# A change to a kernel

A Trainium2 kernel in Tile for eight cores. Each change is traced through the code before it is run; then its result is given, and at the end why.

## The inputs

From the reference program:

~~~python
D_MODEL = 1024
BATCH = 1
SEQ = 256
DEPTH = 1
CHUNK = 64
N_ATTN_HEADS = 8
HEAD_DIM = 64
D_ATTN = N_ATTN_HEADS * HEAD_DIM
LEFT_CHUNKS = 8
BAND = (LEFT_CHUNKS + 1) * CHUNK
REL_MAX = 128
REL_MIN = -(CHUNK - 1)
N_REL = REL_MAX - REL_MIN + 1
D_CONV = D_MODEL - D_ATTN
CONV_WIDTH = 31
D_MIX = D_ATTN + D_CONV
D_IN_COLS = 3 * D_ATTN + 2 * D_CONV
N_EXPERTS = 32
TOP_K = 4
D_EXPERT = D_MODEL
SWIGLU_ALPHA = 1.702
SWIGLU_LIMIT = 7.0
RMS_EPS = 1e-5
LN_EPS = 1e-5
kernel_name = "hymba_conformer_chunkattn_moe_block"
_drawn_inputs = setup_float32
def setup_float32(seed: int = 0) -> dict:
    key = jax.random.key(0)
    ks = jax.random.split(key, 20)
    f32 = jnp.float32
    L = DEPTH
    def nrm(k, shape, scale):
        return scale * jax.random.normal(k, shape, f32)
    return {
        "x": nrm(ks[0], (BATCH, SEQ, D_MODEL), 1.0),
        "norm_mix_g": 1.0 + nrm(ks[1], (L, D_MODEL), 0.02),
        "w_in": nrm(ks[2], (L, D_MODEL, D_IN_COLS), D_MODEL ** -0.5),
        "conv_dw_w": nrm(ks[3], (L, CONV_WIDTH, D_CONV), CONV_WIDTH ** -0.5),
        "conv_dw_b": nrm(ks[4], (L, D_CONV), 0.02),
        "conv_ln_g": 1.0 + nrm(ks[5], (L, D_CONV), 0.02),
        "conv_ln_b": nrm(ks[6], (L, D_CONV), 0.02),
        "rel_bias": nrm(ks[7], (L, N_ATTN_HEADS, N_REL), 0.1),
        "w_out": nrm(ks[8], (L, D_MIX, D_MODEL), D_MIX ** -0.5),
        "norm_ffn_g": 1.0 + nrm(ks[9], (L, D_MODEL), 0.02),
        "router_w": nrm(ks[10], (L, D_MODEL, N_EXPERTS), D_MODEL ** -0.5),
        "router_b": nrm(ks[11], (L, N_EXPERTS), 0.01),
        "exp_w_gate": nrm(ks[12], (L, N_EXPERTS, D_MODEL, D_EXPERT), D_MODEL ** -0.5),
        "exp_b_gate": nrm(ks[13], (L, N_EXPERTS, D_EXPERT), 0.02),
        "exp_w_up": nrm(ks[14], (L, N_EXPERTS, D_MODEL, D_EXPERT), D_MODEL ** -0.5),
        "exp_b_up": nrm(ks[15], (L, N_EXPERTS, D_EXPERT), 0.02),
        "exp_w_down": nrm(ks[16], (L, N_EXPERTS, D_EXPERT, D_MODEL), D_EXPERT ** -0.5),
        "exp_b_down": nrm(ks[17], (L, N_EXPERTS, D_MODEL), 0.02),
        "norm_final_g": 1.0 + nrm(ks[18], (D_MODEL,), 0.02),
    }
def setup_float32(seed=0):
    import zlib
    import numpy as np
    out = dict(_drawn_inputs(seed))
    spreads = {}
    factors = {'exp_b_gate': 6.565, 'exp_b_up': 8.0, 'exp_b_down': 6.317, 'norm_final_g': 2.904}
    for name, (base, spread) in spreads.items():
        noise = np.random.default_rng([zlib.crc32(name.encode()), seed]).standard_normal(out[name].shape)
        drawn = base * np.exp(spread * noise) if base else spread * noise
        out[name] = __import__('jax').numpy.asarray(drawn.astype(out[name].dtype))
    for name, factor in factors.items():
        out[name] = (out[name] * factor).astype(out[name].dtype)
    return out
def setup_inputs():
    return {k: jnp.asarray(v).astype(jnp.bfloat16) for k, v in setup_float32(0).items()}
~~~

## The kernel

This version passes the check below.

~~~python
import concourse.bass as bass
import concourse.tile as tile
from concourse import mybir
ACT = mybir.ActivationFunctionType
OP = mybir.AluOpType
AX = mybir.AxisListType
BF = mybir.dt.bfloat16
F32 = mybir.dt.float32
F16 = mybir.dt.float16
GROUPS = [list(range(8))]
ALL = ("core_a", "core_b", "hbm")
CAP = 64
NE = 4
LIM = 7.0
def input_shard_spec():
    return {
        "conv_dw_w": (None, None, ALL),
        "conv_dw_b": (None, ALL),
        "conv_ln_g": (None, ALL),
        "conv_ln_b": (None, ALL),
        "rel_bias": (None, ALL, None),
        "exp_w_gate": (None, ALL, None, None),
        "exp_b_gate": (None, ALL, None),
        "exp_w_up": (None, ALL, None, None),
        "exp_b_up": (None, ALL, None),
        "exp_w_down": (None, ALL, None, None),
    }
def kernel(tc: tile.TileContext, ins: dict, outs: list) -> None:
    nc = tc.nc
    out = outs[0]
    pe, dve, act, pool, sp = nc.tensor, nc.vector, nc.scalar, nc.gpsimd, nc.sync
    from contextlib import ExitStack
    with ExitStack() as stack:
        cst = stack.enter_context(tc.sbuf_pool(name="cst", bufs=1))
        wrk = stack.enter_context(tc.sbuf_pool(name="wrk", bufs=1))
        c4 = stack.enter_context(tc.sbuf_pool(name="c4", bufs=5))
        wp = stack.enter_context(tc.sbuf_pool(name="wp", bufs=8))
        ps = stack.enter_context(tc.psum_pool(name="ps", bufs=1))
        dr = stack.enter_context(tc.tile_pool(name="dr", bufs=1, space=bass.MemoryType.DRAM))
        def bank(k, dt=F32, name=None):
            return ps.tile([128, 512 if dt == F32 else 1024], dt, tag=f"b{k}", name=name or f"bank{k}")
        def big(name, dt=BF):
            return c4.tile([128, 2112], dt, tag="c4", name=name)
        pid = nc.partition_id()
        xt_ = big("xt")
        xt = xt_[:, 0:2048].rearrange("p (t f) -> p t f", t=2)
        for t, eng in ((0, sp), (1, act)):
            eng.dma_start(out=xt[:, t, :], in_=ins["x"][0, t * 128:(t + 1) * 128, :])
        Ed = dr.tile([1, 512], BF, name="Ed")
        sp.dma_start(out=Ed[0:1, 0:192], in_=ins["rel_bias"][0, 0:1, :])
        sp.dma_start(out=Ed[0:1, 192:320].unsqueeze(2), in_=ins["rel_bias"][0, 0:1, 191:192].unsqueeze(1).to_broadcast([1, 128, 1]))
        w_in = ins["w_in"][0].rearrange("(k p) (b c) -> p k b c", p=128, b=5)
        wi = wrk.tile([128, 8, 5, 64], BF, tag="p5", name="wi")
        gm = wrk.tile([8, 128], BF, name="gm")
        act.dma_start(out=gm[:], in_=ins["norm_mix_g"][0:1, :].rearrange("o (k p) -> (o k) p", p=128))
        for b, eng in ((4, act), (3, sp), (1, act), (0, sp), (2, sp)):
            eng.dma_start(out=wi[:, :, b, :], in_=w_in[:, :, b, bass.ds(pid * 64, 64)])
        Bm = wrk.tile([128, 256], BF, name="Bm")
        rb_ = ins["rel_bias"][0, 0:1, :]
        def toeplitz(src, off, rows, cols):
            return bass.AP(src.tensor, src.offset + off, [[1, rows], [1, cols]])
        cw = wrk.tile([31, 2, 64], BF, name="cw")
        act.dma_start(out=cw[:, 0, :], in_=ins["conv_dw_w"][0])
        act.dma_start(out=cw[:, 1, :], in_=ins["conv_dw_w"][0])
        row = wrk.tile([1, 2432], BF, name="row")
        R_FG, R_NG, R_LG, R_LB, R_RB, R_CB = 0, 1024, 2048, 2112, 2176, 2208
        sp.dma_start(out=Bm[64:128, 0:128], in_=toeplitz(rb_, 0, 64, 128))
        sp.dma_start(out=Bm[0:64, 64:128], in_=toeplitz(rb_, 0, 64, 64))
        sp.dma_start(out=row[0:1, R_LG:R_LG + 64], in_=ins["conv_ln_g"][0:1, :])
        sp.dma_start(out=row[0:1, R_LB:R_LB + 64], in_=ins["conv_ln_b"][0:1, :])
        sp.dma_start(out=row[0:1, R_CB:R_CB + 64], in_=ins["conv_dw_b"][0:1, :])
        wo = wrk.tile([128, 1024], BF, tag="p2d", name="wo")
        sp.dma_start(out=wo[0:64, :], in_=ins["w_out"][0, bass.ds(pid * 64, 64), :])
        sp.dma_start(out=wo[64:128, :], in_=ins["w_out"][0, bass.ds(pid * 64 + 512, 64), :])
        ident = cst.tile([128, 128], BF, name="ident")
        identh = cst.tile([128, 128], F16, name="identh")
        identf = cst.tile([128, 128], F32, name="identf")
        onesf = cst.tile([128, 128], F32, name="onesf")
        onesb = cst.tile([128, 128], BF, name="onesb")
        dve.memset(onesf[:], 1.0)
        dve.memset(onesb[:], 1.0)
        pool.affine_select(out=identh[:], in_=onesb[:], compare_op=OP.is_equal, fill=0.0, base=0, pattern=[[-1, 128]], channel_multiplier=1)
        dve.tensor_copy(out=ident[:], in_=identh[:])
        dve.tensor_copy(out=identf[:], in_=identh[:])
        neghalf = cst.tile([128, 2], F32, name="neghalf")
        dve.memset(neghalf[:], -0.5)
        bg = wrk.tile([128, 128], BF, name="bg")
        bu = wrk.tile([128, 128], BF, name="bu")
        dve.memset(bg[:], 0.0)
        dve.memset(bu[:], 0.0)
        dve.memset(Bm[0:64, 0:64], -1.0e30)
        eap = Ed[0:1, 0:320]
        pool.dma_start(out=Bm[:, 128:256], in_=toeplitz(eap, 64, 128, 128))
        rwb = wrk.tile([128, 4, 64], BF, name="rwb")
        pool.dma_start(out=row[0:1, R_FG:R_FG + 1024], in_=ins["norm_ffn_g"][0:1, :])
        pool.dma_start(out=row[0:1, R_NG:R_NG + 1024], in_=ins["norm_final_g"].rearrange("(o f) -> o f", o=1))
        pool.dma_start(out=row[0:1, R_RB:R_RB + 32], in_=ins["router_b"][0:1, :])
        rwv = ins["router_w"][0].rearrange("(j m h) e -> m j (h e)", j=4, h=2)
        pool.dma_start(out=rwb[:], in_=rwv)
        flip = cst.tile([128, 128], BF, name="flip")
        pool.affine_select(out=flip[:], in_=onesb[:], compare_op=OP.is_equal, fill=0.0, base=-127, pattern=[[1, 128]], channel_multiplier=1)
        xL = wrk.tile([128, 256], BF, name="xL")
        xtok = ins["x"][0].rearrange("(t s a) f -> s t a f", t=2, a=16)
        bdn = wrk.tile([32, 1024], BF, tag="p2e", name="bdn")
        def late_loads():
            yield lambda: sp.dma_start(out=bdn[:], in_=ins["exp_b_down"][0])
            yield lambda: sp.dma_start(out=bg[0:32, :], in_=ins["exp_b_gate"][0].rearrange("e (f p) -> (e f) p", p=128))
            yield lambda: sp.dma_start(out=bu[0:32, :], in_=ins["exp_b_up"][0].rearrange("e (f p) -> (e f) p", p=128))
            for j in range(4):
                for t in range(2):
                    yield lambda j=j, t=t: sp.dma_start(
                        out=xL[32 * j + 16 * t:32 * j + 16 * t + 16, :],
                        in_=xtok[bass.ds(pid, 1), t, :, j * 256:(j + 1) * 256].rearrange("s a f -> (s a) f"),
                    )
        W = {}
        stream = []
        late = late_loads()
        def load_w(kind, e, cols=False):
            t = wp.tile([128, 8, 1024], BF, tag="w", name=f"w_{kind}{e}")
            src = ins[{"g": "exp_w_gate", "u": "exp_w_up", "d": "exp_w_down"}[kind]][0, e]
            src = src.rearrange("(k p) f -> p k f", p=128)
            for i in range(4):
                if cols:
                    d = sp.dma_start(out=t[:, :, i * 256:(i + 1) * 256], in_=src[:, :, i * 256:(i + 1) * 256])
                else:
                    d = sp.dma_start(out=t[:, i * 2:(i + 1) * 2, :], in_=src[:, i * 2:(i + 1) * 2, :])
                if len(stream) >= 3:
                    tc.add_manual_dep(d.ins, stream[-3].ins.name, mybir.DependencyInfo(mybir.DependencyClass.Sync, mybir.DependencyReason.DATA), reason="pace the stream")
                stream.append(d)
                nxt = next(late, None)
                if nxt:
                    nxt()
            W[kind, e] = t
        ORDER = [("g", 0), ("u", 0), ("g", 1), ("u", 1), ("d", 0), ("g", 2), ("u", 2), ("d", 1), ("g", 3), ("u", 3), ("d", 2), ("d", 3)]
        for kind, e in ORDER:
            load_w(kind, e, cols=(kind, e) == ("d", 3))
        utri = cst.tile([128, 128], BF, name="utri")
        pool.affine_select(out=utri[:], in_=onesb[:], compare_op=OP.is_gt, fill=0.0, base=0, pattern=[[1, 128]], channel_multiplier=-1)
        iotac = cst.tile([128, CAP], F32, name="iotac")
        pool.iota(iotac[:], pattern=[[1, CAP]], base=0, channel_multiplier=0, allow_small_or_imprecise_dtypes=True)
        ss = wrk.tile([128, 2], F32, name="ss")
        junk = wrk.tile([128, 1024], BF, tag="p2a", name="junk")
        junk2 = wrk.tile([128, 1024], BF, tag="p2b", name="junk2")
        act.activation(out=junk[:], in_=xt[:, 0, :], func=ACT.Square, accum_out=ss[:, 0:1])
        dve.scalar_tensor_tensor(out=junk2[:], in0=xt[:, 1, :], scalar=1.0, in1=xt[:, 1, :], op0=OP.mult, op1=OP.mult, accum_out=ss[:, 1:2])
        ms = wrk.tile([128, 2], F32, name="ms")
        dve.tensor_scalar(out=ms[:], in0=ss[:], scalar1=1.0 / 1024, scalar2=1e-5, op0=OP.mult, op1=OP.add)
        rs = wrk.tile([128, 2], F32, name="rs")
        pool.tensor_tensor(out=rs[:], in0=ms[:], in1=neghalf[:], op=OP.pow)
        xs_ = big("xs", F16)
        xs = xs_[:, 0:2048].rearrange("p (t f) -> p t f", t=2)
        for t in range(2):
            dve.tensor_scalar(out=xs[:, t, :], in0=xt[:, t, :], scalar1=rs[:, t:t + 1], scalar2=None, op0=OP.mult)
        pg = bank(0, BF)
        pe.transpose(pg[:, 0:8], gm[:], ident[0:8, 0:8])
        gT = wrk.tile([128, 8], F32, name="gT")
        act.copy(out=gT[:], in_=pg[:, 0:8])
        pw = bank(1, BF)
        pe.transpose(pw[:, 0:31], cw[:].rearrange("k s c -> k (s c)"), ident[0:31, 0:31])
        cwT = wrk.tile([128, 32], BF, name="cwT")
        dve.memset(cwT[:, 31:32], 0.0)
        act.mul(out=cwT[:, 0:31], in_=pw[:, 0:31], mul=0.5)
        id64 = wrk.tile([128, 64], BF, name="id64")
        with nc.allow_low_precision(reason="0/1 entries"):
            dve.tensor_reduce(out=id64[:], in_=ident[:].rearrange("p (s c) -> p c s", s=2), axis=AX.X, op=OP.add)
        D = wrk.tile([128, 16, 64], BF, tag="p2c", name="D")
        dve.memset(D[64:128, 0, :], 0.0)
        cwv = cwT[:].rearrange("p (u s) -> p u s", s=2)
        dve.tensor_tensor(out=D[0:64, :, :], in0=id64[0:64, :].unsqueeze(1).to_broadcast([64, 16, 64]),
                          in1=cwv[0:64, :, 0:1].to_broadcast([64, 16, 64]), op=OP.mult)
        dve.tensor_tensor(out=D[64:128, 1:16, :], in0=id64[64:128, :].unsqueeze(1).to_broadcast([64, 15, 64]),
                          in1=cwv[64:128, 0:15, 1:2].to_broadcast([64, 15, 64]), op=OP.mult)
        hT = big("hT", F16)[:, 0:2048].rearrange("p (k n) -> p k n", k=8)
        for k in range(8):
            pt = bank(k % 4, F16)
            for t in range(2):
                pe.transpose(pt[:, t * 128:(t + 1) * 128], xs[:, t, k * 128:(k + 1) * 128], identh[:])
            if k % 2 == 0:
                dve.tensor_scalar(out=hT[:, k, :], in0=pt[:, 0:256], scalar1=gT[:, k:k + 1], scalar2=None, op0=OP.mult)
            else:
                act.activation(out=hT[:, k, :], in_=pt[:, 0:256], func=ACT.Copy, scale=gT[:, k:k + 1])
        wif = wi[:].rearrange("p k b c -> p k (b c)")
        pag = bank(4)
        pqk = bank(5)
        for k in range(8):
            pe.matmul(pag[:, 0:256], lhsT=wif[:, k, 192:320], rhs=hT[:, k, :], start=(k == 0), stop=(k == 7))
        for k in range(8):
            pe.matmul(pqk[:, 0:256], lhsT=wif[:, k, 0:128], rhs=hT[:, k, :], start=(k == 0), stop=(k == 7))
        pv = bank(6)
        for t in range(2):
            for k in range(8):
                pe.matmul(pv[:, t * 64:(t + 1) * 64], lhsT=hT[:, k, t * 128:(t + 1) * 128], rhs=wif[:, k, 128:192], start=(k == 0), stop=(k == 7))
        th = wrk.tile([64, 256], F32, name="th")
        act.activation(out=th[:], in_=pag[64:128, 0:256], func=ACT.Tanh, scale=0.5)
        hc = wrk.tile([128, 288], F16, name="hc")
        dve.memset(hc[:, 0:32], 0.0)
        dve.scalar_tensor_tensor(out=hc[0:64, 30:286], in0=th[:], scalar=1.0, in1=pag[0:64, 0:256], op0=OP.add, op1=OP.mult)
        dve.scalar_tensor_tensor(out=hc[64:128, 31:287], in0=th[:], scalar=1.0, in1=pag[0:64, 0:256], op0=OP.add, op1=OP.mult)
        qT = wrk.tile([64, 256], F16, name="qT")
        kT = wrk.tile([64, 256], F16, name="kT")
        act.mul(out=qT[:], in_=pqk[0:64, 0:256], mul=0.125)
        act.copy(out=kT[:], in_=pqk[64:128, 0:256])
        v = wrk.tile([128, 2, 64], F16, name="v")
        dve.tensor_copy(out=v[:].rearrange("p t c -> p (t c)"), in_=pv[:, 0:128])
        psc = bank(7)
        pe.matmul(psc[:, 0:128], lhsT=Bm[:, 0:128], rhs=flip[:], start=True, stop=False)
        pe.matmul(psc[:, 0:128], lhsT=qT[:, 0:128], rhs=kT[:, 0:128], start=False, stop=True)
        pe.matmul(psc[:, 128:256], lhsT=Bm[:, 128:256], rhs=flip[:], start=True, stop=False)
        pe.matmul(psc[:, 128:256], lhsT=qT[:, 128:256], rhs=kT[:, 0:128], start=False, stop=True)
        pe.matmul(psc[:, 256:384], lhsT=Bm[:, 0:128], rhs=flip[:], start=True, stop=False)
        pe.matmul(psc[:, 256:384], lhsT=qT[:, 128:256], rhs=kT[:, 128:256], start=False, stop=True)
        sc = psc
        nmx = wrk.tile([128, 2], F32, name="nmx")
        sm = wrk.tile([128, 2], F32, name="sm")
        P = wrk.tile([128, 384], F16, name="P")
        rsm = wrk.tile([128, 2], F32, name="rsm")
        for t, (lo, hi) in enumerate(((0, 128), (128, 384))):
            dve.tensor_reduce(out=nmx[:, t:t + 1], in_=sc[:, lo:hi], axis=AX.X, op=OP.max, negate=True)
            act.activation(out=P[:, lo:hi], in_=sc[:, lo:hi], func=ACT.Exp, bias=nmx[:, t:t + 1], accum_out=sm[:, t:t + 1])
        pcv = bank(4)
        for t in range(2):
            for u in range(16):
                c0 = 2 * u + t * 128
                pe.matmul(pcv[:, t * 64:(t + 1) * 64], lhsT=hc[:, c0:c0 + 128], rhs=D[:, u, :], start=(u == 0), stop=(u == 15))
        def brow(pt, lo, n, src, stop=True):
            pe.matmul(pt[:, lo:lo + n], lhsT=onesb[0:1, :], rhs=row[0:1, src:src + n], start=True, stop=stop)
        pb = bank(5)
        brow(pb, 0, 64, R_CB)
        brow(pb, 64, 64, R_LG)
        brow(pb, 128, 64, R_LB)
        brow(pb, 192, 32, R_RB)
        cbb = wrk.tile([128, 224], F32, name="cbb")
        act.copy(out=cbb[:, 0:64], in_=pb[:, 0:64])
        act.mul(out=cbb[:, 64:192], in_=pb[:, 64:192], mul=0.5)
        act.copy(out=cbb[:, 192:224], in_=pb[:, 192:224])
        def bc2(ap):
            return ap.unsqueeze(1).to_broadcast([128, 2, 64])
        cv = wrk.tile([128, 2, 64], F32, name="cv")
        dve.tensor_tensor(out=cv[:], in0=pcv[:, 0:128].rearrange("p (t c) -> p t c", t=2), in1=bc2(cbb[:, 0:64]), op=OP.add)
        cs = wrk.tile([128, 4], F32, name="cs")
        cq = wrk.tile([128, 2, 64], F32, name="cq")
        dve.tensor_reduce(out=cs[:, 0:2], in_=cv[:], axis=AX.X, op=OP.add)
        dve.tensor_tensor(out=cq[:], in0=cv[:], in1=cv[:], op=OP.mult)
        dve.tensor_reduce(out=cs[:, 2:4], in_=cq[:], axis=AX.X, op=OP.add)
        pst = bank(6)
        pe.transpose(pst[0:4, 0:128], cs[:], identf[:])
        st = wrk.tile([4, 128], F32, name="st")
        dve.tensor_copy(out=st[:], in_=pst[0:4, 0:128])
        sta = wrk.tile([32, 128], F32, name="sta")
        with tc.collective(replica_groups=GROUPS, shared_outs=[sta[:]], sems=1, stream="s0") as cc:
            inc = cc.remote_dma_broadcast_einops(sta[:], st[:], remote_sem=cc.sems[0], repeat="R k f -> S (R k) f")
            cc.wait_inc(cc.sems[0], inc, acquire=[sta[:]])
        mix = wrk.tile([128, 2, 128], F16, name="mix")
        ppt = bank(0, F16)
        for i in range(3):
            pe.transpose(ppt[:, i * 128:(i + 1) * 128], P[:, i * 128:(i + 1) * 128], identh[:])
        PT = wrk.tile([128, 384], F16, name="PT")
        dve.tensor_copy(out=PT[:], in_=ppt[:, 0:384])
        dve.reciprocal(out=rsm[:], in_=sm[:])
        pav = bank(1)
        pe.matmul(pav[:, 0:64], lhsT=PT[:, 0:128], rhs=v[:, 0, :], start=True, stop=True)
        pe.matmul(pav[:, 64:128], lhsT=PT[:, 128:256], rhs=v[:, 0, :], start=True, stop=False)
        pe.matmul(pav[:, 64:128], lhsT=PT[:, 256:384], rhs=v[:, 1, :], start=False, stop=True)
        for t in range(2):
            act.activation(out=mix[:, t, 0:64], in_=pav[:, t * 64:(t + 1) * 64], func=ACT.Copy, scale=rsm[:, t:t + 1])
        s32 = wrk.tile([32, 4], F32, name="s32")
        dve.tensor_reduce(out=s32[:], in_=identf[0:32, 0:32].rearrange("p (r k) -> p k r", k=4), axis=AX.X, op=OP.add)
        pst2 = bank(6)
        pe.matmul(pst2[:, 0:4], lhsT=sta[:], rhs=s32[:], start=True, stop=True)
        mo = wrk.tile([128, 4], F32, name="mo")
        dve.tensor_scalar(out=mo[:], in0=pst2[:, 0:4], scalar1=1.0 / 512, scalar2=None, op0=OP.mult)
        m2 = wrk.tile([128, 2], F32, name="m2")
        dve.tensor_tensor(out=m2[:], in0=mo[:, 0:2], in1=mo[:, 0:2], op=OP.mult)
        var = wrk.tile([128, 2], F32, name="var")
        dve.tensor_tensor(out=var[:], in0=mo[:, 2:4], in1=m2[:], op=OP.subtract)
        dve.tensor_scalar(out=var[:], in0=var[:], scalar1=0.0, scalar2=1e-5, op0=OP.max, op1=OP.add)
        lrs = wrk.tile([128, 2], F32, name="lrs")
        pool.tensor_tensor(out=lrs[:], in0=var[:], in1=neghalf[:], op=OP.pow)
        z = wrk.tile([128, 2, 64], F32, name="z")
        for t in range(2):
            dve.tensor_scalar(out=z[:, t, :], in0=cv[:, t, :], scalar1=mo[:, t:t + 1], scalar2=lrs[:, t:t + 1], op0=OP.subtract, op1=OP.mult)
        dve.tensor_tensor(out=z[:], in0=z[:], in1=bc2(cbb[:, 64:128]), op=OP.mult)
        dve.tensor_tensor(out=z[:], in0=z[:], in1=bc2(cbb[:, 128:192]), op=OP.add)
        zt = wrk.tile([128, 2, 64], F32, name="zt")
        act.activation(out=zt[:], in_=z[:], func=ACT.Tanh)
        dve.scalar_tensor_tensor(out=mix[:, :, 64:128], in0=zt[:], scalar=1.0, in1=z[:], op0=OP.add, op1=OP.mult)
        pmt = bank(2, F16)
        for t in range(2):
            pe.transpose(pmt[:, t * 128:(t + 1) * 128], mix[:, t, :], identh[:])
        mixT = wrk.tile([128, 256], F16, name="mixT")
        act.copy(out=mixT[:], in_=pmt[:, 0:256])
        part = big("part1", F16)[:, 0:2048].rearrange("p (t f) -> p t f", t=2)
        for t in range(2):
            for h in range(2):
                po = bank(3 + 2 * t + h)
                pe.matmul(po[:], lhsT=mixT[:, t * 128:(t + 1) * 128], rhs=wo[:, h * 512:(h + 1) * 512], start=True, stop=True)
                (act.copy if h else dve.tensor_copy)(out=part[:, t, h * 512:(h + 1) * 512], in_=po[:])
        recv = big("recv1", F16)[:, 0:2048].rearrange("p (t f) -> p t f", t=2)
        with tc.collective(replica_groups=GROUPS, shared_outs=[recv], sems=1, stream="s1") as cc:
            inc = cc.remote_dma_broadcast_einops(recv, part, remote_sem=cc.sems[0], rearrange="R (S a) t f -> S (R a) t f")
            cc.wait_inc(cc.sems[0], inc, acquire=[recv])
        sel16 = wrk.tile([128, 16], BF, name="sel16")
        selT = wrk.tile([128, 2, 32], BF, name="selT")
        G32 = wrk.tile([128, 32], F32, name="G32")
        G = cst.tile([128, 4, 32], F32, name="G")
        with nc.allow_low_precision(reason="0/1 entries"):
            dve.tensor_reduce(out=sel16[:], in_=ident[:].rearrange("p (r a) -> p a r", a=16), axis=AX.X, op=OP.add)
        dve.memset(selT[:], 0.0)
        for t in range(2):
            pool.tensor_copy(out=selT[:, t, t * 16:(t + 1) * 16], in_=sel16[:])
        dve.tensor_reduce(out=G32[:], in_=identf[:].rearrange("p (j i) -> p i j", i=32), axis=AX.X, op=OP.add)
        pool.tensor_copy(out=G[:], in_=G32[:].unsqueeze(1).to_broadcast([128, 4, 32]))
        pgl = bank(7)
        for i, r in enumerate((R_FG, R_NG)):
            for j in range(4):
                pe.matmul(pgl[32 * j:32 * j + 32, i * 256:(i + 1) * 256], lhsT=onesb[0:1, 0:32], rhs=row[0:1, r + j * 256:r + (j + 1) * 256],
                          start=True, stop=True, tile_position=(0, 32 * j), skip_group_check=True)
        gL = wrk.tile([128, 2, 256], F32, name="gL")
        act.copy(out=gL[:].rearrange("p i c -> p (i c)"), in_=pgl[:])
        def sum_senders(pt, src):
            for t in range(2):
                for j in range(4):
                    pe.matmul(pt[32 * j:32 * j + 32, 0:256], lhsT=selT[:, t, :], rhs=src[:, t, j * 256:(j + 1) * 256],
                              start=(t == 0), stop=(t == 1), tile_position=(0, 32 * j), skip_group_check=True)
        def rstd_of(x, tag, psb):
            sq = wrk.tile([128, 256], F32, tag="sq", name="sq")
            s1 = wrk.tile([128, 1], F32, name=f"s1{tag}")
            act.activation(out=sq[:], in_=x[:], func=ACT.Square, accum_out=s1[:])
            pe.matmul(psb[:, 0:1], lhsT=G[:].rearrange("p j i -> p (j i)"), rhs=s1[:], start=True, stop=True)
            s2 = wrk.tile([128, 1], F32, name=f"s2{tag}")
            dve.tensor_scalar(out=s2[:], in0=psb[:, 0:1], scalar1=1.0 / 1024, scalar2=1e-5, op0=OP.mult, op1=OP.add)
            r = wrk.tile([128, 1], F32, name=f"r{tag}")
            pool.tensor_tensor(out=r[:], in0=s2[:], in1=neghalf[:, 0:1], op=OP.pow)
            return r
        px2 = bank(0)
        sum_senders(px2, recv)
        x2 = wrk.tile([128, 256], F32, name="x2")
        dve.tensor_tensor(out=x2[:], in0=px2[:, 0:256], in1=xL[:], op=OP.add)
        r2 = rstd_of(x2, "x2", bank(1))
        tL = wrk.tile([128, 256], F32, name="tL")
        dve.scalar_tensor_tensor(out=tL[:], in0=x2[:], scalar=r2[:], in1=gL[:, 0, :], op0=OP.mult, op1=OP.mult)
        town = wrk.tile([32, 1056], BF, name="town")
        for j in range(4):
            (act.copy if j % 2 else dve.tensor_copy)(out=town[:, j * 256:(j + 1) * 256], in_=tL[32 * j:32 * j + 32, :])
        rw = wrk.tile([128, 4, 2, 32], F32, name="rw")
        pool.tensor_copy(out=rw[:].rearrange("m j h e -> m j (h e)"), in_=rwb[:])
        ptt = bank(2)
        for h in range(2):
            pe.transpose(ptt[:, h * 128:(h + 1) * 128], tL[:].rearrange("p (m h) -> p h m", h=2)[:, h, :], identf[:])
        tT = wrk.tile([128, 2, 4, 32], F32, name="tT")
        dve.tensor_copy(out=tT[:].rearrange("p h j i -> p (h j i)"), in_=ptt[:, 0:256])
        plg = bank(3)
        for k in range(8):
            pe.matmul(plg[0:32, 0:32], lhsT=tT[:, k % 2, k // 2, :], rhs=rw[:, k // 2, k % 2, :], start=(k == 0), stop=(k == 7))
        lg = wrk.tile([32, 32], F32, name="lg")
        dve.tensor_tensor(out=lg[:], in0=plg[0:32, 0:32], in1=cbb[0:32, 192:224], op=OP.add)
        m8 = wrk.tile([32, 8], F32, name="m8")
        dve.max(out=m8[:], in_=lg[:])
        nm = wrk.tile([32, 1], F32, name="nm")
        dve.tensor_scalar(out=nm[:], in0=m8[:, 0:1], scalar1=-1.0, scalar2=None, op0=OP.mult)
        ex = wrk.tile([32, 32], F32, name="ex")
        act.activation(out=ex[:], in_=lg[:], func=ACT.Exp, bias=nm[:])
        em = wrk.tile([32, 32], F32, name="em")
        es = wrk.tile([32, 1], F32, name="es")
        dve.scalar_tensor_tensor(out=em[:], in0=lg[:], scalar=m8[:, 3:4], in1=ex[:], op0=OP.is_ge, op1=OP.mult, accum_out=es[:])
        er = wrk.tile([32, 1], F32, name="er")
        dve.reciprocal(out=er[:], in_=es[:])
        dve.tensor_scalar(out=town[:, 1024:1056], in0=em[:], scalar1=er[:], scalar2=None, op0=OP.mult)
        tall = big("tall")[:].rearrange("p (t f) -> p t f", t=2)
        with tc.collective(replica_groups=GROUPS, shared_outs=[tall], sems=1, stream="s2") as cc:
            inc = cc.remote_dma_broadcast_einops(tall, town[:], remote_sem=cc.sems[0], repeat="R (t a) f -> S (R a) t f", sizes={"t": 2})
            cc.wait_inc(cc.sems[0], inc, acquire=[tall])
        pct = bank(4, BF)
        pe.transpose(pct[0:32, 0:32], town[:, 1024:1056], ident[0:32, 0:32])
        cT = wrk.tile([32, 32], BF, name="cT")
        act.copy(out=cT[:], in_=pct[0:32, 0:32])
        pbd = bank(5)
        for j in range(4):
            pe.matmul(pbd[32 * j:32 * j + 32, 0:256], lhsT=cT[:], rhs=bdn[:, j * 256:(j + 1) * 256], start=True, stop=True,
                      tile_position=(0, 32 * j), skip_group_check=True)
        xr = wrk.tile([128, 256], F32, name="xr")
        dve.tensor_tensor(out=xr[:], in0=pbd[:, 0:256], in1=x2[:], op=OP.add)
        comb = wrk.tile([128, 2, NE], F32, name="comb")
        dve.tensor_copy(out=comb[:], in_=tall[:, :, bass.ds(pid * NE + 1024, NE)])
        mask = wrk.tile([128, 2, NE], BF, name="mask")
        dve.tensor_scalar(out=mask[:], in0=comb[:], scalar1=0.0, scalar2=None, op0=OP.is_gt)
        ppos = bank(6)
        pe.matmul(ppos[:, 0:NE], lhsT=utri[:], rhs=mask[:, 0, :], start=True, stop=True)
        pe.matmul(ppos[:, NE:2 * NE], lhsT=utri[:], rhs=mask[:, 1, :], start=True, stop=False)
        pe.matmul(ppos[:, NE:2 * NE], lhsT=onesb[:], rhs=mask[:, 0, :], start=False, stop=True)
        pos = wrk.tile([128, 2, NE], F32, name="pos")
        dve.scalar_tensor_tensor(out=pos[:], in0=ppos[:, 0:2 * NE].rearrange("p (t e) -> p t e", t=2), scalar=1.0, in1=mask[:], op0=OP.add, op1=OP.mult)
        dve.tensor_scalar(out=pos[:], in0=pos[:], scalar1=-1.0, scalar2=None, op0=OP.add)
        S = wrk.tile([128, 2, NE, CAP], BF, name="S")
        for t in range(2):
            dve.tensor_tensor(out=S[:, t], in0=iotac[:].unsqueeze(1).to_broadcast([128, NE, CAP]),
                              in1=pos[:, t, :].unsqueeze(2).to_broadcast([128, NE, CAP]), op=OP.is_equal)
        combh = wrk.tile([128, 2, NE], BF, name="combh")
        dve.tensor_scalar(out=combh[:], in0=comb[:], scalar1=0.5, scalar2=None, op0=OP.mult)
        Sw = wrk.tile([128, 2, NE, 2, CAP], BF, tag="p2d", name="Sw")
        for t in range(2):
            for d in range(2):
                pool.tensor_tensor(out=Sw[:, t, :, d, :], in0=S[:, t], in1=combh[:, t, :].unsqueeze(2).to_broadcast([128, NE, CAP]), op=OP.mult)
        xe = big("xe")[:, 0:2048].rearrange("p (k n) -> p k n", k=8)
        for kk in range(4):
            pgt = bank(kk)
            for k2 in range(2):
                k = 2 * kk + k2
                for t in range(2):
                    pe.matmul(pgt[:, k2 * 256:(k2 + 1) * 256], lhsT=tall[:, t, k * 128:(k + 1) * 128],
                              rhs=S[:, t].rearrange("p e c -> p (e c)"), start=(t == 0), stop=(t == 1))
            (act.copy if kk % 2 else dve.tensor_copy)(out=xe[:, 2 * kk:2 * kk + 2, :].rearrange("p k n -> p (k n)"), in_=pgt[:])
        ohot = wrk.tile([128, 32, CAP], BF, tag="p5", name="ohot")
        pool.tensor_copy(out=ohot[:], in_=ident[:, 0:32].unsqueeze(2).to_broadcast([128, 32, CAP]))
        SwT = wrk.tile([128, NE, 256], BF, name="SwT")
        def build_swt(e):
            pw_ = bank(7, BF)
            for t in range(2):
                pe.transpose(pw_[:, t * 128:(t + 1) * 128], Sw[:, t, e].rearrange("p d c -> p (d c)"), ident[:])
            act.copy(out=SwT[:, e, :], in_=pw_[:, 0:256])
        acc = {}
        hid = {}
        def gate_up(e):
            pgu = []
            for kind, brows, bk in (("g", bg, 4), ("u", bu, 5)):
                p = bank(bk, name=f"p{kind}")
                w = W[kind, e]
                for f in range(8):
                    o = p[:, f * CAP:(f + 1) * CAP]
                    pe.matmul(o, lhsT=brows[:], rhs=ohot[:, e * 8 + f, :], start=True, stop=False)
                    for k in range(8):
                        pe.matmul(o, lhsT=w[:, k, f * 128:(f + 1) * 128], rhs=xe[:, k, e * CAP:(e + 1) * CAP],
                                  start=False, stop=(k == 7))
                pgu.append(p)
            g = wrk.tile([128, 512], F32, tag="p2a", name="g")
            dve.tensor_scalar(out=g[:], in0=pgu[0][:], scalar1=LIM, scalar2=None, op0=OP.min)
            t_ = wrk.tile([128, 512], F32, tag="p2b", name="t")
            act.activation(out=t_[:], in_=g[:], func=ACT.Tanh, scale=0.851)
            u = wrk.tile([128, 512], F32, tag="p2c", name="u")
            dve.tensor_scalar(out=u[:], in0=pgu[1][:], scalar1=LIM, scalar2=-LIM, op0=OP.min, op1=OP.max)
            dve.scalar_tensor_tensor(out=u[:], in0=u[:], scalar=1.0, in1=g[:], op0=OP.add, op1=OP.mult)
            h = wrk.tile([128, 8, CAP], BF, tag=f"hid{e % 2}", name="hid")
            dve.scalar_tensor_tensor(out=h[:].rearrange("p f c -> p (f c)"), in0=t_[:], scalar=1.0, in1=u[:], op0=OP.add, op1=OP.mult)
            hid[e] = h
        def down(e):
            py = bank(6, name="py")
            w = W["d", e]
            for k in range(8):
                for h in range(2):
                    pe.matmul(py[64 * h:64 * h + 64, :], lhsT=hid[e][:, k, :], rhs=w[:, k, h * 512:(h + 1) * 512],
                              start=(k == 0), stop=(k == 7), tile_position=(0, 64 * h), skip_group_check=True)
            y = wrk.tile([128, 512], BF, tag=f"y{e % 2}", name="y")
            dve.tensor_copy(out=y[:, 0:256], in_=py[:, 0:256])
            act.copy(out=y[:, 256:512], in_=py[:, 256:512])
            for t in range(2):
                for h in range(2):
                    if (t, h) not in acc:
                        acc[t, h] = bank(2 * t + h, name=f"acc{t}{h}")
                    pe.matmul(acc[t, h][:], lhsT=SwT[64 * h:64 * h + 64, e, t * 128:(t + 1) * 128], rhs=y[64 * h:64 * h + 64, :],
                              start=(e == 0), stop=(e == NE - 1), skip_group_check=True)
        for e in range(NE):
            build_swt(e)
        gate_up(0)
        gate_up(1)
        down(0)
        gate_up(2)
        down(1)
        gate_up(3)
        down(2)
        down(3)
        part2 = big("part2")[:, 0:2048].rearrange("p (t f) -> p t f", t=2)
        for t in range(2):
            for h in range(2):
                (act.copy if h else dve.tensor_copy)(out=part2[:, t, h * 512:(h + 1) * 512], in_=acc[t, h][:])
        recv2 = big("recv2")[:, 0:2048].rearrange("p (t f) -> p t f", t=2)
        with tc.collective(replica_groups=GROUPS, shared_outs=[recv2], sems=1, stream="s3") as cc:
            inc = cc.remote_dma_broadcast_einops(recv2, part2, remote_sem=cc.sems[0], rearrange="R (S a) t f -> S (R a) t f")
            cc.wait_inc(cc.sems[0], inc, acquire=[recv2])
        px3 = bank(4)
        sum_senders(px3, recv2)
        x3 = wrk.tile([128, 256], F32, name="x3")
        dve.tensor_tensor(out=x3[:], in0=px3[:, 0:256], in1=xr[:], op=OP.add)
        r3 = rstd_of(x3, "x3", bank(5))
        fin = wrk.tile([32, 1024], BF, tag="p2e", name="fin")
        x3g = wrk.tile([128, 256], F32, name="x3g")
        dve.tensor_tensor(out=x3g[:], in0=x3[:], in1=gL[:, 1, :], op=OP.mult)
        for j in range(4):
            sl = slice(32 * j, 32 * j + 32)
            if j % 2:
                act.activation(out=fin[:, j * 256:(j + 1) * 256], in_=x3g[sl, :], func=ACT.Copy, scale=r3[sl, :])
            else:
                dve.tensor_scalar(out=fin[:, j * 256:(j + 1) * 256], in0=x3g[sl, :], scalar1=r3[sl, :], scalar2=None, op0=OP.mult)
        ev = big("every")[:, 0:2048].rearrange("p (t f) -> p t f", t=2)
        with tc.collective(replica_groups=GROUPS, shared_outs=[ev], sems=1, stream="s4") as cc:
            inc = cc.remote_dma_broadcast_einops(ev, fin[:], remote_sem=cc.sems[0], repeat="R (t a) f -> S (R a) t f", sizes={"t": 2})
            cc.wait_inc(cc.sems[0], inc, acquire=[ev])
        sp.dma_start(out=out[0].rearrange("(t p) f -> p t f", p=128), in_=ev)
~~~

## The check

Each version is built for the chip and then run in the instruction-level simulator with its race detector on. The run must end, and the outputs must be finite and agree with the reference within bounds. A version can fail by a data race, a semaphore race, a deadlock, NaN or inf, wrong values, a read of memory that it has not written, or a refusal by the build. The simulator fills memory that was never written with NaN and refuses most reads of bytes that still belong to an earlier tile. Tile gives a tile its slot at its first write; tiles of one tag take their slots in the order in which the code first writes them, while other ready work may be reordered; a deadlock over slots is found when the kernel is built.

## Change 1, to the kernel above

~~~diff
--- before.py
+++ after.py
@@ -46,30 +46,25 @@
         xt = xt_[:, 0:2048].rearrange("p (t f) -> p t f", t=2)
         for t, eng in ((0, sp), (1, act)):
             eng.dma_start(out=xt[:, t, :], in_=ins["x"][0, t * 128:(t + 1) * 128, :])
+        w_in = ins["w_in"][0].rearrange("(k p) (b c) -> p k b c", p=128, b=5)
+        wi = wrk.tile([128, 8, 5, 64], BF, tag="p5", name="wi")
+        for b, eng in ((3, sp), (4, act), (0, sp), (1, act), (2, sp)):
+            eng.dma_start(out=wi[:, :, b, :], in_=w_in[:, :, b, bass.ds(pid * 64, 64)])
+        wo = wrk.tile([128, 1024], BF, tag="p2d", name="wo")
+        gm = wrk.tile([8, 128], BF, name="gm")
+        act.dma_start(out=gm[:], in_=ins["norm_mix_g"][0:1, :].rearrange("o (k p) -> (o k) p", p=128))
+        cw = wrk.tile([31, 2, 64], BF, name="cw")
+        act.dma_start(out=cw[:, 0, :], in_=ins["conv_dw_w"][0])
+        act.dma_start(out=cw[:, 1, :], in_=ins["conv_dw_w"][0])
         Ed = dr.tile([1, 512], BF, name="Ed")
         sp.dma_start(out=Ed[0:1, 0:192], in_=ins["rel_bias"][0, 0:1, :])
         sp.dma_start(out=Ed[0:1, 192:320].unsqueeze(2), in_=ins["rel_bias"][0, 0:1, 191:192].unsqueeze(1).to_broadcast([1, 128, 1]))
-        w_in = ins["w_in"][0].rearrange("(k p) (b c) -> p k b c", p=128, b=5)
-        wi = wrk.tile([128, 8, 5, 64], BF, tag="p5", name="wi")
-        gm = wrk.tile([8, 128], BF, name="gm")
-        act.dma_start(out=gm[:], in_=ins["norm_mix_g"][0:1, :].rearrange("o (k p) -> (o k) p", p=128))
-        for b, eng in ((4, act), (3, sp), (1, act), (0, sp), (2, sp)):
-            eng.dma_start(out=wi[:, :, b, :], in_=w_in[:, :, b, bass.ds(pid * 64, 64)])
         Bm = wrk.tile([128, 256], BF, name="Bm")
         rb_ = ins["rel_bias"][0, 0:1, :]
         def toeplitz(src, off, rows, cols):
             return bass.AP(src.tensor, src.offset + off, [[1, rows], [1, cols]])
-        cw = wrk.tile([31, 2, 64], BF, name="cw")
-        act.dma_start(out=cw[:, 0, :], in_=ins["conv_dw_w"][0])
-        act.dma_start(out=cw[:, 1, :], in_=ins["conv_dw_w"][0])
         row = wrk.tile([1, 2432], BF, name="row")
         R_FG, R_NG, R_LG, R_LB, R_RB, R_CB = 0, 1024, 2048, 2112, 2176, 2208
-        sp.dma_start(out=Bm[64:128, 0:128], in_=toeplitz(rb_, 0, 64, 128))
-        sp.dma_start(out=Bm[0:64, 64:128], in_=toeplitz(rb_, 0, 64, 64))
-        sp.dma_start(out=row[0:1, R_LG:R_LG + 64], in_=ins["conv_ln_g"][0:1, :])
-        sp.dma_start(out=row[0:1, R_LB:R_LB + 64], in_=ins["conv_ln_b"][0:1, :])
-        sp.dma_start(out=row[0:1, R_CB:R_CB + 64], in_=ins["conv_dw_b"][0:1, :])
-        wo = wrk.tile([128, 1024], BF, tag="p2d", name="wo")
         sp.dma_start(out=wo[0:64, :], in_=ins["w_out"][0, bass.ds(pid * 64, 64), :])
         sp.dma_start(out=wo[64:128, :], in_=ins["w_out"][0, bass.ds(pid * 64 + 512, 64), :])
         ident = cst.tile([128, 128], BF, name="ident")
@@ -84,13 +79,15 @@
         dve.tensor_copy(out=identf[:], in_=identh[:])
         neghalf = cst.tile([128, 2], F32, name="neghalf")
         dve.memset(neghalf[:], -0.5)
+        eps = cst.tile([128, 1], F32, name="eps")
+        dve.memset(eps[:], 1e-5)
+        warm = cst.tile([128, 1], F32, name="warm")
         bg = wrk.tile([128, 128], BF, name="bg")
         bu = wrk.tile([128, 128], BF, name="bu")
         dve.memset(bg[:], 0.0)
         dve.memset(bu[:], 0.0)
         dve.memset(Bm[0:64, 0:64], -1.0e30)
         eap = Ed[0:1, 0:320]
-        pool.dma_start(out=Bm[:, 128:256], in_=toeplitz(eap, 64, 128, 128))
         rwb = wrk.tile([128, 4, 64], BF, name="rwb")
         pool.dma_start(out=row[0:1, R_FG:R_FG + 1024], in_=ins["norm_ffn_g"][0:1, :])
         pool.dma_start(out=row[0:1, R_NG:R_NG + 1024], in_=ins["norm_final_g"].rearrange("(o f) -> o f", o=1))
@@ -103,6 +100,12 @@
         xtok = ins["x"][0].rearrange("(t s a) f -> s t a f", t=2, a=16)
         bdn = wrk.tile([32, 1024], BF, tag="p2e", name="bdn")
         def late_loads():
+            yield lambda: sp.dma_start(out=Bm[64:128, 0:128], in_=toeplitz(rb_, 0, 64, 128))
+            yield lambda: sp.dma_start(out=Bm[0:64, 64:128], in_=toeplitz(rb_, 0, 64, 64))
+            yield lambda: sp.dma_start(out=Bm[:, 128:256], in_=toeplitz(eap, 64, 128, 128))
+            yield lambda: sp.dma_start(out=row[0:1, R_CB:R_CB + 64], in_=ins["conv_dw_b"][0:1, :])
+            yield lambda: sp.dma_start(out=row[0:1, R_LG:R_LG + 64], in_=ins["conv_ln_g"][0:1, :])
+            yield lambda: sp.dma_start(out=row[0:1, R_LB:R_LB + 64], in_=ins["conv_ln_b"][0:1, :])
             yield lambda: sp.dma_start(out=bdn[:], in_=ins["exp_b_down"][0])
             yield lambda: sp.dma_start(out=bg[0:32, :], in_=ins["exp_b_gate"][0].rearrange("e (f p) -> (e f) p", p=128))
             yield lambda: sp.dma_start(out=bu[0:32, :], in_=ins["exp_b_up"][0].rearrange("e (f p) -> (e f) p", p=128))
@@ -127,9 +130,10 @@
                 if len(stream) >= 3:
                     tc.add_manual_dep(d.ins, stream[-3].ins.name, mybir.DependencyInfo(mybir.DependencyClass.Sync, mybir.DependencyReason.DATA), reason="pace the stream")
                 stream.append(d)
-                nxt = next(late, None)
-                if nxt:
-                    nxt()
+                for _ in range(3 if len(stream) <= 2 else 1):
+                    nxt = next(late, None)
+                    if nxt:
+                        nxt()
             W[kind, e] = t
         ORDER = [("g", 0), ("u", 0), ("g", 1), ("u", 1), ("d", 0), ("g", 2), ("u", 2), ("d", 1), ("g", 3), ("u", 3), ("d", 2), ("d", 3)]
         for kind, e in ORDER:
@@ -458,6 +462,28 @@
                         acc[t, h] = bank(2 * t + h, name=f"acc{t}{h}")
                     pe.matmul(acc[t, h][:], lhsT=SwT[64 * h:64 * h + 64, e, t * 128:(t + 1) * 128], rhs=y[64 * h:64 * h + 64, :],
                               start=(e == 0), stop=(e == NE - 1), skip_group_check=True)
+        partA = big("partA")[:, 0:1536].rearrange("p (t f) -> p t f", t=2)
+        partB = wrk.tile([128, 2, 256], BF, name="partB")
+        def down_last(q):
+            e = NE - 1
+            py = bank(6 + q % 2, name="pyq")
+            w = W["d", e]
+            for k in range(8):
+                for h in range(2):
+                    c0 = q * 256 + h * 128
+                    pe.matmul(py[64 * h:64 * h + 64, 0:128], lhsT=hid[e][:, k, :], rhs=w[:, k, c0:c0 + 128],
+                              start=(k == 0), stop=(k == 7), tile_position=(0, 64 * h), skip_group_check=True)
+            y = wrk.tile([128, 128], BF, tag=f"yq{q % 2}", name="yq")
+            dve.tensor_copy(out=y[:], in_=py[:, 0:128])
+            for t in range(2):
+                a = acc[t, q // 2]
+                for h in range(2):
+                    c0 = (q % 2) * 256 + h * 128
+                    pe.matmul(a[:, c0:c0 + 128], lhsT=SwT[64 * h:64 * h + 64, e, t * 128:(t + 1) * 128], rhs=y[64 * h:64 * h + 64, :],
+                              start=False, stop=True, skip_group_check=True)
+                dst = partB[:, t, :] if q == 3 else partA[:, t, q * 256:(q + 1) * 256]
+                c0 = (q % 2) * 256
+                (act.copy if t else dve.tensor_copy)(out=dst, in_=a[:, c0:c0 + 256])
         for e in range(NE):
             build_swt(e)
         gate_up(0)
@@ -466,32 +492,43 @@
         gate_up(2)
         down(1)
         gate_up(3)
+        act.activation(out=warm[:], in_=neghalf[:, 0:1], func=ACT.Sqrt, scale=-1.0)
         down(2)
-        down(3)
-        part2 = big("part2")[:, 0:2048].rearrange("p (t f) -> p t f", t=2)
-        for t in range(2):
-            for h in range(2):
-                (act.copy if h else dve.tensor_copy)(out=part2[:, t, h * 512:(h + 1) * 512], in_=acc[t, h][:])
-        recv2 = big("recv2")[:, 0:2048].rearrange("p (t f) -> p t f", t=2)
-        with tc.collective(replica_groups=GROUPS, shared_outs=[recv2], sems=1, stream="s3") as cc:
-            inc = cc.remote_dma_broadcast_einops(recv2, part2, remote_sem=cc.sems[0], rearrange="R (S a) t f -> S (R a) t f")
-            cc.wait_inc(cc.sems[0], inc, acquire=[recv2])
+        for q in range(4):
+            down_last(q)
+        recvA = big("recvA")[:, 0:1536].rearrange("p (t f) -> p t f", t=2)
+        recvB = wrk.tile([128, 2, 256], BF, name="recvB")
         px3 = bank(4)
-        sum_senders(px3, recv2)
-        x3 = wrk.tile([128, 256], F32, name="x3")
-        dve.tensor_tensor(out=x3[:], in0=px3[:, 0:256], in1=xr[:], op=OP.add)
-        r3 = rstd_of(x3, "x3", bank(5))
-        fin = wrk.tile([32, 1024], BF, tag="p2e", name="fin")
+        pe.matmul(px3[:, 0:256], lhsT=identf[:], rhs=xr[:], start=True, stop=False, skip_group_check=True)
+        s1 = wrk.tile([128, 1], F32, name="s1")
+        sq3 = wrk.tile([128, 256], F32, tag="sq", name="sq3")
         x3g = wrk.tile([128, 256], F32, name="x3g")
-        dve.tensor_tensor(out=x3g[:], in0=x3[:], in1=gL[:, 1, :], op=OP.mult)
-        for j in range(4):
-            sl = slice(32 * j, 32 * j + 32)
-            if j % 2:
-                act.activation(out=fin[:, j * 256:(j + 1) * 256], in_=x3g[sl, :], func=ACT.Copy, scale=r3[sl, :])
-            else:
-                dve.tensor_scalar(out=fin[:, j * 256:(j + 1) * 256], in0=x3g[sl, :], scalar1=r3[sl, :], scalar2=None, op0=OP.mult)
+        for nm, snd, rcv, js in (("s3", partA, recvA, (0, 1, 2)), ("s5", partB[:], recvB[:], (3,))):
+            with tc.collective(replica_groups=GROUPS, shared_outs=[rcv], sems=1, stream=nm) as cc:
+                inc = cc.remote_dma_broadcast_einops(rcv, snd, remote_sem=cc.sems[0], rearrange="R (S a) t f -> S (R a) t f")
+                cc.wait_inc(cc.sems[0], inc, acquire=[rcv])
+            for t in range(2):
+                for j in js:
+                    pe.matmul(px3[32 * j:32 * j + 32, 0:256], lhsT=selT[:, t, :], rhs=rcv[:, t, (j - js[0]) * 256:(j - js[0] + 1) * 256],
+                              start=False, stop=(t == 1), tile_position=(0, 32 * j), skip_group_check=True)
+            sl = slice(32 * js[0], 32 * js[-1] + 32)
+            act.activation(out=sq3[sl, :], in_=px3[sl, 0:256], func=ACT.Square, accum_out=s1[sl, :])
+            dve.tensor_tensor(out=x3g[sl, :], in0=px3[sl, 0:256], in1=gL[sl, 1, :], op=OP.mult)
+        pss = bank(5)
+        pe.matmul(pss[:, 0:1], lhsT=G[:].rearrange("p j i -> p (j i)"), rhs=s1[:], start=True, stop=True)
+        std = wrk.tile([128, 1], F32, name="std")
+        act.activation(out=std[:], in_=pss[:, 0:1], func=ACT.Sqrt, scale=1.0 / 1024, bias=eps[:])
+        fin = wrk.tile([128, 256], BF, name="fin")
+        dve.tensor_scalar(out=fin[:], in0=x3g[:], scalar1=std[:], scalar2=None, op0=OP.divide)
         ev = big("every")[:, 0:2048].rearrange("p (t f) -> p t f", t=2)
-        with tc.collective(replica_groups=GROUPS, shared_outs=[ev], sems=1, stream="s4") as cc:
-            inc = cc.remote_dma_broadcast_einops(ev, fin[:], remote_sem=cc.sems[0], repeat="R (t a) f -> S (R a) t f", sizes={"t": 2})
-            cc.wait_inc(cc.sems[0], inc, acquire=[ev])
-        sp.dma_start(out=out[0].rearrange("(t p) f -> p t f", p=128), in_=ev)
+        outv = out[0].rearrange("(t p) f -> p t f", p=128)
+        for i in range(2):
+            evh = ev[:, :, i * 512:(i + 1) * 512]
+            with tc.collective(replica_groups=GROUPS, shared_outs=[evh], sems=1, stream=f"s{6 + i}") as cc:
+                inc = 0
+                for j in (2 * i, 2 * i + 1):
+                    inc += cc.remote_dma_broadcast_einops(ev[:, :, j * 256:(j + 1) * 256], fin[32 * j:32 * j + 32, :], remote_sem=cc.sems[0],
+                                                          repeat="R (t a) f -> S (R a) t f", sizes={"t": 2})
+                cc.wait_inc(cc.sems[0], inc, acquire=[evh])
+        for i, eng in ((0, sp), (1, act)):
+            eng.dma_start(out=outv[:, :, i * 512:(i + 1) * 512], in_=ev[:, :, i * 512:(i + 1) * 512])
~~~

### Trace

1. The hunks in order:
   - Prologue: the `wi`, `gm`, `cw`, `Ed` and `wo` loads are reordered; the three `Bm` loads and three `row` loads leave this place.
   - Constants: `eps` and `warm` are added; the pool-queue load of `Bm[:, 128:256]` goes.
   - `late_loads`: six entries are added in front, pulled three at a time for the first two stream DMAs.
   - `down_last(q)`: new, on banks 6 and 7, `acc`, `yq0/1`, `partA` (tag c4) and `partB`.
   - Tail: a `Sqrt` into `warm`; exchanges s3 and s5 into `recvA`/`recvB`; `px3` in bank 4; `pss` in bank 5; `std` and `fin` [128,256]; exchanges s6 and s7; two output DMAs.

2. Does every moved load still come before its reader? The late list has 6 + 3 + 8 = 17 entries. Stream DMA 1 pulls three (all of `Bm`), DMA 2 pulls three (`R_CB`, `R_LG`, `R_LB`), and DMAs 3 to 13 pull one each. There are 48 stream DMAs, so the list empties within the fourth weight tile. The loop over `ORDER` is written before `psc` and `brow`, so the writes are traced before the reads.
   `Ed` is written in columns 0:320 before `toeplitz(eap, 64, 128, 128)`, whose last element is 64 + 127 + 127 = 318. The data dependence on tile `Ed` orders that read; the shared sp queue would not. `Bm[0:64, 0:64]` keeps its memset. Closed.

3. Can the pacing now block the late loads? The ninth weight tile is the first to wait for a slot of `wp`. The late entries are all issued by the fourth tile. No cycle appears.

4. Space, bytes per partition.
   - `wp`: 8 × 16384 = 131072. `c4`: 5 × 4224 = 21120.
   - `cst`: 3072 of matrices plus `neghalf`, `eps`, `warm` at 32 each = 3168.
   - `wrk`: loads up to `bdn` 16640; to `id64` 23104; to `v` 25984; to `P` 26848; to `sta` 29824; to `mixT` 32800; to `gL` 35136; to `tT` 42464; router 42976; to `SwT` 47264; `hid` and `y` 51360; then `partB` 1024, `yq` 512, `recvB` 1024, `s1` 32, `x3g` 1024, `std` 32, `fin` 512 give 55520.
   
   The total is 210880. About 208 KiB, 212992, is usable, so roughly 2112 bytes remain. It fits, narrowly.

5. Slots of tag c4, by first write: xt 0, xs 1, hT 2, part1 3, recv1 4, tall 0, xe 1, partA 2, recvA 3, every 4. `partA` is named early but first written in `down_last(0)`. It takes the slot of hT, and hT was last read by the projections. No slot deadlock.

6. Arithmetic of `down_last`. For q=0, h=0 and 1 take weight columns 0:128 and 128:256 into `py[0:64, 0:128]` and `py[64:128, 0:128]`, which are different quadrants of bank 6. Both use K=128, so there is one row tile and two column tiles. `y[64h:64h+64]` then holds column block h.
   The `acc` matmuls place block h at `c0 = (q % 2) * 256 + h * 128`. For q=0 the columns are 0 and 128 of `acc[t,0]`; for q=3, 256 and 384 of `acc[t,1]`. `start=False` adds, since e=0 set the bits over all 512 columns and reads clear none. The arithmetic is right.

7. Is each `acc` write safe against its neighbour on TensorE? Before, the h=0 matmul wrote `acc[t, 0]` and the h=1 matmul wrote `acc[t, 1]`: the operand at partitions 0:64 always went to one bank and the operand at 64:128 to another. Now `a = acc[t, q // 2]` is fixed outside the h loop.
   At q=0, t=0: h=0 reads `SwT[0:64, 3, 0:128]` and `y[0:64]`, writing bank 0 columns 0:128. The next instruction, h=1, reads `SwT[64:128, 3, 0:128]` and `y[64:128]`, writing bank 0 columns 128:256. Both outputs cover all 128 partitions, hence the same four quadrants.
   These are row tiles at 0 and 64 with K=64. The Trainium skill's TensorE page says matmuls in distinct row groups run concurrently, with starts about 4 ns apart; N=128 takes about 53 ns of streaming when warm.

8. Does queue order or a semaphore part them? Both are on the PE queue with disjoint columns, and no instruction of `down_last` lies between. The Trainium skill's PSUM page says different row tiles may not access one bank at the same time and that software must synchronise them. It gives the measured result as `PSUM_COLLISION` at four or more columns, and disjoint columns in a bank do not help against collisions.
   Tile gives two TensorE instructions queue order only, which is named as insufficient exactly across row tiles. Nothing printed puts a wait here. The pair recurs for every q and t: eight times, in banks 0 to 3. This is a PSUM bank conflict.

9. Could the matmuls be taken as one row tile? No `tile_position` is given, but the skill ties the row to the operand's start partition, here 0 and 64 with 64 rows each. The strips do not overlap, so no array conflict serialises them.

10. Evacuation: `act.copy`/`dve.tensor_copy` read `acc[t, 0]` columns 0:256 while q=1 writes columns 256:512 of that bank. Those are different engines on one bank, so Tile serialises them. Closed.

11. `px3`: `identf` with `start=True` seeds x2 plus the bias rows over 128 partitions, then `selT` adds with `start=False`, K=128 throughout. The j=3 matmuls follow reads of `px3[0:96]` in the same bank, and Tile orders PE against ACT and DVE. `s1`, `x3g` and `sq3` are written on 0:96 and then 96:128 before `pss` or `fin` reads them.

12. `std` is sqrt(sum/1024 + 1e-5), positive. `divide` by a [128,1] fp32 operand equals the old scaling. `warm` takes sqrt(0.5), finite and unread.

13. Exchanges s6 and s7: each makes two sends of 32 tokens by 256 columns from `fin[32j:32j+32]`, sums `inc` and waits once for the total on its own semaphore. j=0,1 fill columns 0:512; j=2,3 fill 512:1024. The two output DMAs read the acquired halves. s3 and s5 likewise have one semaphore each.

14. Weighing: loads, space, slots, sums and exchanges close. What stays open is the pair of row tiles in one `acc` bank, adjacent on PE with no wait, first met in `down_last(0)`, before any new exchange. The forecast is a PSUM bank conflict between two unordered TensorE writes.

Verdict before the run: it fails with a data race (chance of passing: 27 in 100).

### Result

The version failed with a data race.

~~~text
concourse.bass_interp.WorkerRaceCondition: Worker process crashed during simulation: 1 (exit code 1), 2 (exit code 1), 3 (exit code 1), 4 (exit code 1), 5 (exit code 1), 6 (exit code 1), 7 (exit code 1), 8 (exit code 1)
Worker 1 raised bass_rust.PsumBankConflict: PSUM bank conflict (core 0): PE WRITE(acc00_982) and the earlier PE WRITE(acc00_982) both use PSUM bank 0, partitions 0-31, and nothing orders them: the earlier instruction is PE instruction #1640 and engine PE is only synchronized with PE instructions through #1622. PSUM collision: two Tensor Engine matmuls from different row tiles (stationary operands at SBUF partitions 0 and 64, tiling mode 64x128) write the same PSUM bank quadrant (partitions 0-127 and 0-127) without ordering. The PE array runs different row tiles of one tiling mode concurrently; [cut]
Prior Instruction I-1368 :  PE Matmult wait:S[DVE_88]>=92 out=[dt.float32@acc00_982_set:[[512, 128], [1, 128]]] in=[dt.bfloat16@yq_1366_set:[[128, 64], [1, 128]], dt.bfloat16@SwT_633_set+768:[[1024, 64], [1, 128]]] start_tensor_calc=False stop_tensor_calc=True tile_size=(64, 128) tile_position=(0, 0) ldweights=False  layer=timed_kernel
Current Instruction I-1369 :  PE Matmult out=[dt.float32@acc00_982_set+128:[[512, 128], [1, 128]]] in=[dt.bfloat16@yq_1366_set+8192:[[128, 64], [1, 128]], dt.bfloat16@SwT_633_set+66304:[[1024, 64], [1, 128]]] start_tensor_calc=False stop_tensor_calc=True tile_size=(64, 128) tile_position=(64, 0) ldweights=False  update:S[PE_88]+=10 layer=timed_kernel
Prior Instruction Traceback:
File "kernel.py", line 498, in kernel
down_last(q)
File "kernel.py", line 482, in down_last
pe.matmul(a[:, c0:c0 + 128], lhsT=SwT[64 * h:64 * h + 64, e, t * 128:(t + 1) * 128], rhs=y[64 * h:64 * h + 64, :],
~~~

## Trying a fix

Steps 7 and 8 found this fault. I-1368 and I-1369 are the h=0 and h=1 matmuls of `down_last(0)`, t=0, from row tiles 0 and 64, both writing acc00 in bank 0. The repair must bring both column blocks through one row tile.

~~~diff
--- before.py
+++ after.py
@@ -474,14 +474,13 @@
                     pe.matmul(py[64 * h:64 * h + 64, 0:128], lhsT=hid[e][:, k, :], rhs=w[:, k, c0:c0 + 128],
                               start=(k == 0), stop=(k == 7), tile_position=(0, 64 * h), skip_group_check=True)
-            y = wrk.tile([128, 128], BF, tag=f"yq{q % 2}", name="yq")
-            dve.tensor_copy(out=y[:], in_=py[:, 0:128])
+            y = wrk.tile([64, 256], BF, tag=f"yq{q % 2}", name="yq")
+            for h in range(2):
+                dve.tensor_copy(out=y[:, h * 128:(h + 1) * 128], in_=py[64 * h:64 * h + 64, 0:128])
             for t in range(2):
                 a = acc[t, q // 2]
-                for h in range(2):
-                    c0 = (q % 2) * 256 + h * 128
-                    pe.matmul(a[:, c0:c0 + 128], lhsT=SwT[64 * h:64 * h + 64, e, t * 128:(t + 1) * 128], rhs=y[64 * h:64 * h + 64, :],
-                              start=False, stop=True, skip_group_check=True)
+                c0 = (q % 2) * 256
+                pe.matmul(a[:, c0:c0 + 256], lhsT=SwT[0:64, e, t * 128:(t + 1) * 128], rhs=y[:],
+                          start=False, stop=True, skip_group_check=True)
                 dst = partB[:, t, :] if q == 3 else partA[:, t, q * 256:(q + 1) * 256]
-                c0 = (q % 2) * 256
                 (act.copy if t else dve.tensor_copy)(out=dst, in_=a[:, c0:c0 + 256])
         for e in range(NE):
~~~

Each q and t now has one matmul from row tile 0, with the same products since both halves of `SwT` are equal. The two `yq` slots add 512 bytes, giving 211392 of about 208 KiB. At q=2, row tile 0 follows `down(2)` at row 64 in banks 1 and 3, but the wait for `y` should part them. The untested split exchanges are the main remaining risk. Chance of passing: 77 in 100.

The patched version stopped with an error in the simulator.

~~~text
concourse.bass_interp.WorkerFailure: Worker process crashed during simulation: 1 (exit code 1), 2 (exit code 1), 3 (exit code 1), 5 (exit code 1), 6 (exit code 1), 7 (exit code 1), 8 (exit code 1)
Worker 1 raised NotImplementedError: DVE TensorScalarPtr wait:S[Activation_88]>=48 out=[dt.bfloat16@fin_1478_set:[[256, 128], [1, 256]]] in=[dt.float32@x3g_1451_set:[[256, 128], [1, 256]], dt.float32@std_1476_set:[[1, 128], [1, 1]]] op0=AluOpType.divide reverse0=False op1=AluOpType.bypass reverse1=False apply_transpose=False is_tensor_scalar_addr=False is_scalar_tensor_tensor=False is_tensor_tensor_scan=False negate_second_output=False  update:S[DVE_88]++1 layer=timed_kernel: divide has no VectorE implementation on trn2 (neuron-cc rejects it); use GpSimd
(The other workers' errors are in this exception's `raised`, and on stderr.)
~~~

### A second try, on top of the first

The first cause held and its patch closed it: worker 1 passed the `acc` matmuls and reached the final scaling, where a second fault that the race had hidden shows. The message names a DVE instruction with output `fin`, inputs `x3g` and `std`, and op0 divide, and says that divide has no VectorE implementation on trn2. The change set this off: it replaced the multiply by `r3`, a power of -0.5 made on Pool, with `std` from `Sqrt` and one `dve.tensor_scalar` using `OP.divide`. Step 12 judged only the value of that division, not whether the engine has it. The repair must supply 1/std and multiply. `dve.reciprocal` is already used on `sm` and `es`, so it serves here, in place on the 128 by 1 tile `std`. No other printed line uses `OP.divide`.

~~~diff
--- before.py
+++ after.py
@@ -519,5 +519,6 @@
         act.activation(out=std[:], in_=pss[:, 0:1], func=ACT.Sqrt, scale=1.0 / 1024, bias=eps[:])
         fin = wrk.tile([128, 256], BF, name="fin")
-        dve.tensor_scalar(out=fin[:], in0=x3g[:], scalar1=std[:], scalar2=None, op0=OP.divide)
+        dve.reciprocal(out=std[:], in_=std[:])
+        dve.tensor_scalar(out=fin[:], in0=x3g[:], scalar1=std[:], scalar2=None, op0=OP.mult)
         ev = big("every")[:, 0:2048].rearrange("p (t f) -> p t f", t=2)
         outv = out[0].rearrange("(t p) f -> p t f", p=128)
~~~

The scaling becomes a reciprocal and a multiply, both already used on DVE in this kernel. `std` is at least sqrt(1e-5), so the reciprocal is finite, and Tile orders the in-place write between `Sqrt` and the multiply. No space is added. What remains unseen is the part after `fin`: exchanges s6 and s7 into the halves of `ev`, each with two sends on one semaphore, and the two output loads' comparison. Chance of passing: 85 in 100.

The patched version passed the check.

The run confirms both patches together: the race is gone, and `reciprocal` with `mult` gives values within bounds; it was not run on a chip. The first patch cures the conflict by replacing the h=0 and h=1 matmuls with one matmul from row tile 0 for each q and t. The first try said "must" too strongly: a wait between the two row tiles would also have parted them. The last forecast's "the two output loads" are stores into `outv`. No other printed place needs mending.

## Why change 1 failed

The deciding rule is in the Trainium skill's PSUM page: different row tiles may not write one bank and quadrant at the same time, and software has to part them. In `down`, the h index chose the bank (`acc[t, h]`), so adjacent row tiles wrote different banks. `down_last` chooses it by `q // 2`, outside the h loop.

The second rule comes from the simulator's message: VectorE on trn2 has no implementation of divide. Before the change the scaling was a multiply by a power taken on Pool, so no VectorE instruction used `OP.divide`.

A chip would be harmed by the first fault: that page reports error 1004 for such a pair at four or more columns per matmul, and here each writes 128.

The trace in hindsight. The forecast was right. Steps 7 and 8 decided it.

Step 1 is false in "the three `Bm` loads and three `row` loads leave this place": two `Bm` loads leave the prologue, and the third is the pool-queue load that the same step lists under the constants. In step 4 the subtotals labelled `id64` and `P` also count `D` and `rsm`, which are declared after them; the total stands.

The result settles step 9's doubt: the builder did take tile_size (64, 128). Step 12 accepted `divide` by its value alone, and step 14 therefore left one open point where there were two. The failing version was built with the `divide`, but its run stopped before reaching it; the first try reached it and was refused. The space total in step 4 is not contradicted, since the build reached simulation. The patched version also bears out the closings of steps 11 and 13: the seeded sum in `px3` and the split exchanges passed with it.

To carry over. When a change regroups matmuls from different row tiles of one tiling mode, here those at partitions 0 and 64, check that no two of them write the same PSUM bank and quadrant without a wait or an explicit drain that orders them; disjoint columns and PE queue order do not separate such row tiles. When it swaps an operation, check that the engine has it as well as that the value is right.
